# A change to a kernel

A Trainium2 kernel in Tile. Each change is traced through the code before it is run; then its result is given, and at the end why.

## The inputs

From the reference program:

~~~python
D_MODEL = 1024
BATCH = 1
SEQ = 512
DEPTH = 1
HEAD_DIM = 64
N_HEADS = D_MODEL // HEAD_DIM
N_MOBA = N_HEADS // 4
N_FOX = (N_HEADS - N_MOBA) // 2
N_DIL = N_HEADS - N_MOBA - N_FOX
N_ALIBI = N_MOBA + N_DIL
MOBA_BLOCK = 256
MOBA_TOPK = 3
MOBA_QCHUNK = 32
FOX_QBLOCK = 128
DIL_PAIRS = ((128, 1), (512, 4), (2048, 16))
DIL_BLOCK = 128
D_FF = 4 * D_MODEL
QKV_COLS = 3 * D_MODEL
FOX_GATE_COLS = N_FOX * HEAD_DIM
N_IN_COLS = QKV_COLS + N_FOX + FOX_GATE_COLS
W_MOBA = N_MOBA * HEAD_DIM
W_FOX = N_FOX * HEAD_DIM
ATTN_SCALE = HEAD_DIM ** -0.5
EPS = 1e-6
NEG_INF = -1e30
kernel_name = "hymba_moba_fox_dilated_block"
_drawn_inputs = setup_inputs
def setup_inputs(seed: int = 0) -> dict:
    key = jax.random.key(seed)
    ks = jax.random.split(key, 11)
    f32 = jnp.float32
    return {
        "x": jax.random.normal(ks[0], (BATCH, SEQ, D_MODEL), f32),
        "attn_norm": 1.0 + 0.02 * jax.random.normal(ks[1], (DEPTH, D_MODEL), f32),
        "w_in": jax.random.normal(ks[2], (DEPTH, D_MODEL, N_IN_COLS), f32) * D_MODEL ** -0.5,
        "b_forget": 2.0 + 0.5 * jax.random.normal(ks[3], (DEPTH, N_FOX), f32),
        "q_gain": 1.0 + 0.02 * jax.random.normal(ks[4], (DEPTH, N_HEADS, HEAD_DIM), f32),
        "k_gain": 1.0 + 0.02 * jax.random.normal(ks[5], (DEPTH, N_HEADS, HEAD_DIM), f32),
        "out_gain": 1.0 + 0.02 * jax.random.normal(ks[6], (DEPTH, D_MODEL), f32),
        "w_out": jax.random.normal(ks[7], (DEPTH, D_MODEL, D_MODEL), f32) * D_MODEL ** -0.5,
        "mlp_norm": 1.0 + 0.02 * jax.random.normal(ks[8], (DEPTH, D_MODEL), f32),
        "w_up": jax.random.normal(ks[9], (DEPTH, D_MODEL, D_FF), f32) * D_MODEL ** -0.5,
        "w_down": jax.random.normal(ks[10], (DEPTH, D_FF, D_MODEL), f32) * D_FF ** -0.5,
    }
def setup_inputs(seed=0):
    import zlib
    import numpy as np
    out = dict(_drawn_inputs(seed))
    spreads = {}
    factors = {'q_gain': 5.286, 'k_gain': 5.007, 'out_gain': 3.959, 'mlp_norm': 3.796}
    for name, (base, spread) in spreads.items():
        noise = np.random.default_rng([zlib.crc32(name.encode()), seed]).standard_normal(out[name].shape)
        drawn = base * np.exp(spread * noise) if base else spread * noise
        out[name] = __import__('jax').numpy.asarray(drawn.astype(out[name].dtype))
    for name, factor in factors.items():
        out[name] = (out[name] * factor).astype(out[name].dtype)
    return out
~~~

## The kernel

This version passes the check below.

~~~python
import math
from contextlib import ExitStack
from functools import partial
import numpy as np
import concourse.bass as bass
import concourse.tile as tile
from concourse import mybir
from concourse._compat import with_exitstack
F32 = mybir.dt.float32
F32R = mybir.dt.float32r
I32 = mybir.dt.int32
AF = mybir.ActivationFunctionType
ALU = mybir.AluOpType
AX = mybir.AxisListType
P = 128
D = 1024
S = 512
NT = S // P
NK = D // P
DH = 64
DFF = 4096
NFOX = 6
EPS = 1e-6
BIG = 1.0e30
WARM = 8
AHEAD = 2
STATS_AT = 20
N_MOBA, N_DIL = 4, 6
DIL_PAIRS = ((128, 1), (512, 4), (2048, 16))
HEADS = list(range(0, 4)) + list(range(10, 16)) + list(range(4, 10))
GROUPS = ((0, 4, 0), (4, 10, 5), (10, 16, 2))
FOX0 = 10
IN_CHUNKS = (
    ("qk", 0), ("v", 0), ("qk", 1), ("v", 1), ("qk", 2), ("v", 2), ("qk", 3), ("v", 3), ("g", 0),
)
def chunk_columns(kind, i):
    if kind == "qk":
        return [(m * D + DH * h, DH) for m in range(2) for h in HEADS[4 * i : 4 * i + 4]]
    if kind == "v":
        forget = [(3 * D, NFOX)] if i == 2 else []
        return [(2 * D + DH * h, DH) for h in HEADS[4 * i : 4 * i + 4]] + forget
    return [(3 * D + NFOX, NFOX * DH)]
class Stream:
    RAW_BUFS = {"wraw": 3, "ublk": 5}
    def __init__(self, nc, raw_pools, split_pool, ahead):
        self.nc, self.raw_pools, self.split_pool = nc, raw_pools, split_pool
        self.ahead = ahead
        self.pieces = []
        self.groups = []
        self.loads = []
        self.n_loaded = self.n_split = 0
        self.raw, self.parts = {}, {}
        self.busy = {"wraw": [], "ublk": []}
    def add(self, sources, width, gains=None, made=None, ring="wraw"):
        first = len(self.loads)
        for src in sources:
            self.loads.append((ring, src, width))
        count = 1 if made else sources[0].shape[1]
        g = dict(loads=list(range(first, len(self.loads))), count=count, width=width, gains=gains, made=made)
        self.groups.append(g)
        for j in range(count):
            self.pieces.append((len(self.groups) - 1, j))
        return len(self.groups) - 1
    def load_until(self, n):
        while self.n_loaded < min(n, len(self.loads)):
            ring, src, width = self.loads[self.n_loaded]
            if len(self.busy[ring]) >= self.RAW_BUFS[ring] or ring not in self.raw_pools:
                return
            count = src.shape[1]
            t = self.raw_pools[ring].tile([P, 1024], F32, name=ring)[:, : count * width]
            t = t.rearrange("p (c n) -> p c n", n=width)
            self.nc.sync.dma_start(t, src)
            self.raw[self.n_loaded] = t
            self.busy[ring].append(self.n_loaded)
            self.n_loaded += 1
    def release(self, i):
        self.raw.pop(i)
        self.busy[self.loads[i][0]].remove(i)
    def split_group(self, g):
        nc, group = self.nc, self.groups[g]
        if group["loads"]:
            self.load_until(group["loads"][-1] + 1)
        count, width = group["count"], group["width"]
        raw = group["made"]() if group["made"] else self.raw[group["loads"][0]]
        hi = self.split_pool.tile([P, 1024], F32R, name="whi")
        lo = self.split_pool.tile([P, 1024], F32R, name="wlo")
        self.parts[g] = (hi, lo)
        if group["made"]:
            hi, lo = (x.rearrange("p (k n) -> p k n", k=4) for x in (hi, lo))
        else:
            hi, lo = (x[:, : count * width].rearrange("p (c n) -> p c n", n=width) for x in (hi, lo))
        if group["gains"] is None:
            nc.scalar.copy(hi, raw)
            nc.vector.tensor_tensor(lo, raw, hi.bitcast(F32), op=ALU.subtract)
        else:
            for j, gain in enumerate(group["gains"]):
                nc.scalar.activation(hi[:, j], raw[:, j], AF.Copy, scale=gain)
                nc.vector.scalar_tensor_tensor(
                    lo[:, j], raw[:, j], gain, hi[:, j].bitcast(F32), op0=ALU.mult, op1=ALU.subtract
                )
        if not group["made"]:
            self.release(group["loads"][0])
    def split_until(self, n):
        n = min(n, len(self.pieces))
        while n and self.n_split <= self.pieces[n - 1][0]:
            self.split_group(self.n_split)
            self.n_split += 1
    def load_more(self, n):
        g = self.pieces[min(n, len(self.pieces)) - 1][0]
        last = max((x for h in self.groups[: g + 1] for x in h["loads"]), default=-1)
        self.load_until(last + 1)
    def take(self, i):
        self.split_until(i + 1 + self.ahead)
        self.load_more(i + 1 + self.ahead + 6)
        g, j = self.pieces[i]
        hi, lo = self.parts[g]
        w = self.groups[g]["width"]
        return hi[:, j * w : (j + 1) * w], lo[:, j * w : (j + 1) * w]
    def take_made(self, i):
        self.split_until(i + 1 + self.ahead)
        self.load_more(i + 1 + self.ahead + 6)
        return (x.rearrange("p (k n) -> p k n", k=4) for x in self.parts[self.pieces[i][0]])
@with_exitstack
def hymba_block(ctx: ExitStack, tc: tile.TileContext, a, out):
    nc = tc.nc
    PS = bass.MemoryType.PSUM
    const = ctx.enter_context(tc.tile_pool(name="const", bufs=1))
    small = ctx.enter_context(tc.tile_pool(name="small", bufs=2))
    raws = ctx.enter_context(tc.tile_pool(name="raws", bufs=3))
    splits = ctx.enter_context(tc.tile_pool(name="splits", bufs=3))
    psum = ctx.enter_context(tc.tile_pool(name="psum", bufs=4, space=PS))
    dram = ctx.enter_context(tc.tile_pool(name="dram", bufs=1, space=bass.MemoryType.DRAM))
    def bank(tag):
        return psum.tile([P, 512], F32, name=tag, tag=tag)
    gains = const.tile([P, 3, NK], F32, name="gains")
    ident = const.tile([P, P], F32, name="ident")
    identr = const.tile([P, P], F32R, name="identr")
    diag = const.tile([P, P], F32R, name="diag")
    ones = const.tile([P, P], F32, name="ones")
    w = Stream(nc, {"wraw": raws}, splits, AHEAD)
    def runs(src, ks, width, size, gains=None, alone=0):
        first, i = len(w.pieces), 0
        while i < len(ks):
            n = 1
            while i >= alone and n < size and i + n < len(ks) and ks[i + n] == ks[i] + n:
                n += 1
            g = None if gains is None else [gains[:, k : k + 1] for k in ks[i : i + n]]
            w.add([src[:, ks[i] : ks[i] + n, :]], width, gains=g)
            i += n
        return first
    in_first, out_first, down_first, up_first = [], {}, {}, {}
    for c in range(len(IN_CHUNKS)):
        src = a[f"w_in{c}"]
        n = src.shape[2]
        in_first.append(runs(src, list(range(NK)), n, 1024 // n, alone=0 if c else 2))
    OUT_ORDER = [(0, 0, (0, 1, 5, 6, 7)), (1, 0, (0, 1, 5, 6, 7)), (0, 1, (2, 3, 4)), (1, 1, (2, 3, 4))]
    for c, part, ks in OUT_ORDER:
        out_first[c, part] = runs(a["w_out"][c], ks, 512, 2, gains=gains[:, 1])
    up0_first = runs(a["w_up0"], list(range(NK)), 512, 2)
    def made(u, n):
        blocks = BLOCKS[n]
        def f():
            raw = [w.raw[up_load[u, b]] for b in blocks]
            if n in (1, 2, 4):
                t = raw[0]
            else:
                t = mlp_pools["sum"].tile([P, 4, 256], F32, name="wsum")
                if n == 5:
                    nc.vector.tensor_tensor(t, raw[0], raw[1], op=ALU.add)
                elif n == 6:
                    nc.vector.tensor_tensor(t, usum[u, 5], raw[0], op=ALU.subtract)
                elif n == 3:
                    nc.vector.tensor_tensor(t, raw[0], usum[u, 6], op=ALU.subtract)
                else:
                    nc.vector.tensor_tensor(t, raw[0], raw[1], op=ALU.subtract)
                usum[u, n] = t
            for b in blocks:
                if LAST[b] == n:
                    w.release(up_load[u, b])
            return t
        return f
    up_load, usum, mlp_pools = {}, {}, {}
    BLOCKS = {1: (0,), 5: (1, 2), 2: (3,), 6: (0,), 3: (3,), 7: (0, 1), 4: (2,)}
    LAST = {0: 7, 1: 7, 2: 4, 3: 3}
    PERIOD = (1, 5, "d00", 2, 6, "d01", 3, 7, "d10", 4, "d11")
    new = {1: (0,), 5: (1, 2), 2: (3,)}
    for u in range(1, 9):
        for what in PERIOD:
            if isinstance(what, str):
                c, p = int(what[1]), int(what[2])
                k = 4 * (u - 1) + 2 * p
                down_first[u - 1, c, p] = runs(a["w_down"][c], [k, k + 1], 512, 2)
            elif u < 8:
                up_first[u, what] = len(w.pieces)
                for b in new.get(what, ()):
                    up_load[u, b] = len(w.loads) + new[what].index(b)
                w.add([a["w_up"][u - 1, b] for b in new.get(what, ())], 256, made=made(u, what), ring="ublk")
    def product(first, ks, operands, banks_n, done, G=2):
        n = len(ks)
        acc = [None] * banks_n
        head, tail = list(range(min(G, n))), list(range(max(G, n - G), n))
        mid = [k for k in range(n) if k not in head and k not in tail]
        order = [(k, b) for b in range(banks_n) for k in head]
        order += [(k, b) for k in mid for b in range(banks_n)]
        order += [(k, b) for b in range(banks_n) for k in tail]
        if first == 0:
            wh, wl = w.take(0)
            acc = [bank("acc") for _ in range(banks_n)]
            for m in (0, 2, 1):
                for b in range(banks_n):
                    pairs, view = operands(ks[0], b, wh, wl)
                    lhs, rhs = pairs[m]
                    nc.tensor.matmul(view(acc[b]), lhsT=lhs, rhs=rhs, start=(m == 0), stop=False)
            order = [(k, b) for k, b in order if k > 0]
        for k, b in order:
            wh, wl = w.take(first + k)
            if acc[b] is None:
                acc[b] = bank("acc")
            pairs, view = operands(ks[k], b, wh, wl)
            dst = view(acc[b])
            for m, (lhs, rhs) in enumerate(pairs):
                nc.tensor.matmul(
                    dst, lhsT=lhs, rhs=rhs, start=(k == 0 and m == 0), stop=(k == n - 1 and m == 2)
                )
            if k == n - 1:
                done(b, acc[b])
            yield
    def rsqrt(y, v, n, t=None):
        t = small.tile([P, 32], F32, name="rs_t")[:, :n] if t is None else t
        nc.vector.tensor_scalar(
            y.bitcast(I32), v.bitcast(I32), -0.5, 1597463007.0, op0=ALU.mult, op1=ALU.add
        )
        for _ in range(3):
            nc.vector.scalar_tensor_tensor(t, y, -0.5, v, op0=ALU.mult, op1=ALU.mult)
            nc.vector.tensor_tensor(t, t, y, op=ALU.mult)
            nc.vector.scalar_tensor_tensor(y, t, 1.5, y, op0=ALU.add, op1=ALU.mult)
    p1 = ExitStack()
    xpool = p1.enter_context(tc.tile_pool(name="xpool", bufs=1))
    tokp = p1.enter_context(tc.tile_pool(name="tokp", bufs=5))
    att_stack = ExitStack()
    att = att_stack.enter_context(tc.tile_pool(name="att", bufs=2, side="right"))
    nc.vector.memset(ones, 1.0)
    warm = small.tile([P, 1], F32, name="warm", bufs=1)
    nc.scalar.activation(warm, ones[:, :1], AF.Ln)
    idle = bank("m")
    for _ in range(WARM):
        nc.tensor.matmul(idle[:, :P], lhsT=ones, rhs=ones, start=True, stop=True)
    nc.gpsimd.dma_start(gains, a["gains"])
    w.load_until(1)
    xh = xpool.tile([P, NK, S], F32R, name="xh")
    xl = xpool.tile([P, NK, S], F32R, name="xl")
    xsq = [tokp.tile([P, S], F32, name="qksq", bufs=2) for _ in range(2)]
    xraw = []
    for k in range(NK):
        xraw.append(att.tile([P, S], F32, name="xraw", tag=f"stk{k % 3}", bufs=3))
        (nc.sync if k else nc.scalar).dma_start(xraw[k], a["xT"][k * P : (k + 1) * P, :])
        w.load_until(min(k + 1, 3))
    for k in range(NK):
        raw, gain = xraw[k], gains[:, 0, k : k + 1]
        if k == 0:
            nc.vector.tensor_scalar(xh[:, k], raw, gain, None, op0=ALU.mult)
        else:
            nc.scalar.activation(xh[:, k], raw, AF.Copy, scale=gain)
        nc.vector.scalar_tensor_tensor(
            xl[:, k], raw, gain, xh[:, k].bitcast(F32), op0=ALU.mult, op1=ALU.subtract
        )
        w.split_until(min(k + 1, 3))
        if k % 4 == 0:
            nc.scalar.activation(xsq[k // 4], raw, AF.Square)
        else:
            sq = tokp.tile([P, S], F32, name="qkraw", bufs=5)
            nc.scalar.activation(sq, raw, AF.Square)
            (nc.gpsimd, nc.vector)[k // 4].tensor_tensor(xsq[k // 4], xsq[k // 4], sq, op=ALU.add)
    nc.scalar.dma_start(ident, a["ident"])
    mask = tokp.tile([P, S], F32, name="qkraw", bufs=5)[:, :P]
    nc.scalar.dma_start(mask, a["diag"])
    nc.vector.tensor_copy(diag, mask)
    bfb = const.tile([P, NFOX], F32, name="bfb")
    nc.scalar.dma_start(
        bfb, bass.AP(tensor=a["b_forget"].tensor, offset=a["b_forget"].offset, ap=[[0, P], [1, NFOX]])
    )
    ax = const.tile([P, NT], F32, name="ax")
    eax = const.tile([P, NT], F32, name="eax")
    rx = const.tile([P, NT], F32, name="rx")
    def x_stats():
        ps = bank("m")
        for t in range(NT):
            for m in range(2):
                nc.tensor.matmul(
                    ps[:, t : t + 1], lhsT=xsq[m][:, t * P : (t + 1) * P], rhs=ones[:, :1],
                    start=(m == 0), stop=(m == 1),
                )
        nc.vector.tensor_scalar(ax, ps[:, :NT], 1.0 / D, EPS, op0=ALU.mult, op1=ALU.add)
        nc.vector.tensor_scalar(eax, ax, EPS, None, op0=ALU.mult)
        rsqrt(rx, ax, NT)
    nc.vector.tensor_copy(identr, ident)
    o_grp = [att.tile([P, NT, (h1 - h0) * DH], F32, name=f"o{g}", bufs=1) for g, (h0, h1, _) in enumerate(GROUPS)]
    gsig = att.tile([P, NT, NFOX * DH], F32, name="gsig", bufs=1)
    qkst, vst = {}, {}
    cum_d = dram.tile([NFOX, S], F32, name="cum_d")
    def in_operands(n):
        def f(k, t, wh, wl):
            h = xh[:, k, t * P : (t + 1) * P]
            lo = xl[:, k, t * P : (t + 1) * P]
            return ((h, wh), (h, wl), (lo, wh)), lambda acc: acc[:, :n]
        return f
    def qk_done(i):
        state = {}
        def load_gain():
            qg = tokp.tile([P, 256], F32, name="qg", bufs=1)
            kg = tokp.tile([P, 256], F32, name="kg", bufs=1)
            for dst, name in ((qg, "q_gain"), (kg, "k_gain")):
                src = a[name]
                nc.scalar.dma_start(
                    dst, bass.AP(tensor=src.tensor, offset=src.offset + 256 * i, ap=[[0, P], [1, 256]])
                )
            tc.keep_in_program_order(
                nc.vector.scalar_tensor_tensor(kg, qg, -(DH**-0.5), kg, op0=ALU.mult, op1=ALU.mult)
            )
            return kg
        def done(t, acc):
            if t == 0:
                state["kg"] = load_gain()
                state["v"] = small.tile([P, NT, 8], F32, name="qkv")
            raw = tokp.tile([P, 512], F32, name="qkraw", bufs=5)
            sq = tokp.tile([P, 512], F32, name="qksq", bufs=2)
            nc.scalar.activation(sq, acc, AF.Square)
            nc.scalar.copy(raw, acc)
            nc.gpsimd.tensor_tensor(raw[:, 256:], raw[:, 256:], state["kg"], op=ALU.mult)
            ss = small.tile([P, 8], F32, name="qkss")
            nc.vector.tensor_reduce(ss, sq.rearrange("p (h d) -> p h d", d=DH), axis=AX.X, op=ALU.add)
            nc.vector.tensor_scalar(
                state["v"][:, t], ss, 1.0 / DH, eax[:, t : t + 1], op0=ALU.mult, op1=ALU.add
            )
            state[t] = raw.rearrange("p (h d) -> p h d", d=DH)
        def root():
            y = small.tile([P, NT, 8], F32, name="qky")
            rsqrt(y.rearrange("p a b -> p (a b)"), state["v"].rearrange("p a b -> p (a b)"), 32)
            state["y"] = y
        def norm(t):
            raw = state[t]
            nc.vector.tensor_tensor(
                raw, raw, state["y"][:, t].unsqueeze(2).broadcast_to([P, 8, DH]), op=ALU.mult
            )
            split = att.tile([P, 8, 2, DH], F32R, name="qks", bufs=5)
            nc.scalar.copy(split[:, :, 0], raw)
            nc.vector.tensor_tensor(split[:, :, 1], raw, split[:, :, 0].bitcast(F32), op=ALU.subtract)
            qkst[i, t] = split
        return done, root, norm
    fl = const.tile([P, NT, NFOX], F32, name="fl")
    def v_done(i):
        def done(t, acc):
            v = att.tile([P, 4, 2, DH], F32R, name="vs", bufs=8)
            av = acc[:, :256].rearrange("p (h d) -> p h d", d=DH)
            nc.scalar.activation(v[:, :, 0], av, AF.Copy, scale=rx[:, t : t + 1])
            nc.vector.scalar_tensor_tensor(
                v[:, :, 1], av, rx[:, t : t + 1], v[:, :, 0].bitcast(F32),
                op0=ALU.mult, op1=ALU.subtract,
            )
            vst[i, t] = v
            if i == 2:
                nc.vector.scalar_tensor_tensor(
                    fl[:, t], acc[:, 256 : 256 + NFOX], rx[:, t : t + 1], bfb, op0=ALU.mult, op1=ALU.add
                )
                if t == NT - 1:
                    forget()
        return done
    lf = const.tile([P, NT, NFOX], F32, name="lf")
    def forget():
        e = small.tile([P, NT, NFOX], F32, name="fe", bufs=1)
        nc.vector.scalar_tensor_tensor(e, fl, -1.0, fl, op0=ALU.mult, op1=ALU.min)
        nc.scalar.activation(e, e, AF.Exp)
        nc.scalar.activation(e, e, AF.Ln, bias=1.0)
        nc.vector.scalar_tensor_tensor(lf, fl, 0.0, e, op0=ALU.min, op1=ALU.subtract)
    def cumulate():
        pt = bank("m")
        for u in range(NT):
            nc.tensor.transpose(out=pt[:NFOX, u * P : (u + 1) * P], in_=lf[:, u], identity=ident)
        cum = small.tile([NFOX, S], F32, name="cum", bufs=1)
        one = ones[:NFOX, :1].broadcast_to([NFOX, S])
        nc.vector.tensor_tensor_scan(cum, one, pt[:NFOX], 0.0, op0=ALU.mult, op1=ALU.add)
        nc.gpsimd.dma_start(cum_d, cum)
    def g_done(t, acc):
        nc.scalar.activation(gsig[:, t], acc[:, : NFOX * DH], AF.Copy, scale=rx[:, t : t + 1])
    def gate():
        tc.keep_in_program_order(nc.scalar.activation(gsig, gsig, AF.Sigmoid))
    heads = {h: {} for h in range(16)}
    def bias_tiles(h):
        st = heads[h]
        if h >= FOX0:
            ck = att.tile([P, S], F32, name="ck")
            nc.gpsimd.dma_start(
                ck, bass.AP(tensor=cum_d.tensor, offset=cum_d.offset + S * (h - FOX0), ap=[[0, P], [1, S]])
            )
            st["b"] = ck
        else:
            b = att.tile([P, S], F32, name="alibi")
            nc.gpsimd.dma_start(b, a["alibi"][h])
            st["b"] = b
    def stack_step(h, which):
        def f():
            st = heads[h]
            i, j = divmod(h, 4)
            if which == 0:
                bias_tiles(h)
            ps = bank("m")
            for t in range(NT):
                src = qkst[i, t][:, 4 * which + j].rearrange("p a d -> p (a d)")
                nc.tensor.transpose(out=ps[:, t * P : (t + 1) * P].bitcast(F32R), in_=src, identity=identr)
            dst = att.tile([P, S], F32R, name=f"stk{which}", bufs=3)
            nc.scalar.copy(dst, ps)
            if which == 1:
                other = att.tile([P, S], F32R, name="stk2", bufs=3)
                nc.scalar.dma_start(other[:DH].bitcast(F32), dst[DH:].bitcast(F32))
                nc.scalar.dma_start(other[DH:].bitcast(F32), dst[:DH].bitcast(F32))
                st[2] = other
            st[which] = dst
        return f
    def s_step(h, i):
        def f():
            st = heads[h]
            n = (i + 1) * P
            ps = bank("m")
            for m in (1, 2):
                nc.tensor.matmul(
                    ps[:, :n], lhsT=st[0][:, i * P : (i + 1) * P], rhs=st[m][:, :n],
                    start=(m == 1), stop=(m == 2 and h < FOX0),
                )
            if h >= FOX0:
                nc.tensor.matmul(ps[:, n - P : n], lhsT=identr, rhs=diag, start=False, stop=True)
            if i == 0:
                st["mn"] = small.tile([P, NT], F32, name="mn", bufs=3)
                st["den"] = small.tile([P, NT], F32, name="den", bufs=3)
                st["p"] = {}
            mn = st["mn"][:, i : i + 1]
            bias = st["b"][:, :n] if h >= FOX0 else st["b"][:, S - n :]
            nc.vector.tensor_tensor_reduce(ps[:, :n], ps[:, :n], bias, 1.0, 3.0e38, ALU.add, ALU.min, mn)
            p = att.tile([P, n], F32, name=f"p{i}")
            nc.scalar.activation(p, ps[:, :n], AF.Exp, bias=mn, scale=-1.0, accum_out=st["den"][:, i : i + 1])
            st["p"][i] = p
        return f
    BANKS = (((0, 0), (0, 1), (0, 2), (0, 3)), ((1, 1), (1, 2), (1, 3)), ((2, 2), (2, 3), (3, 3)))
    def pt_step(h, b):
        def f():
            st = heads[h]
            ps = bank("m")
            for n, (j, i) in enumerate(BANKS[b]):
                nc.tensor.transpose(
                    out=ps[:, n * P : (n + 1) * P], in_=st["p"][i][:, j * P : (j + 1) * P], identity=ident
                )
            n = len(BANKS[b]) * P
            hi = att.tile([P, n], F32R, name=f"pth{b}", bufs=1)
            lo = att.tile([P, n], F32R, name=f"ptl{b}", bufs=1)
            nc.scalar.copy(hi, ps[:, :n])
            nc.vector.tensor_tensor(lo, ps[:, :n], hi.bitcast(F32), op=ALU.subtract)
            st["pt", b] = (hi, lo)
        return f
    def av_step(h, half):
        def f():
            st = heads[h]
            if half == 0:
                st["ot"] = bank("m")
            ot = st["ot"]
            blocks = (
                (0, st["pt", 0][half]), (1, st["pt", 1][half]),
                (2, st["pt", 2][half][:, :256]), (3, st["pt", 2][half][:, 256:384]),
            )
            for j, p in blocks:
                v = vst[h // 4, j][:, h % 4].rearrange("p a d -> p (a d)")
                nc.tensor.matmul(
                    ot[:, j * P :], lhsT=v, rhs=p, start=(half == 0 and j == 0), stop=(half == 1 and j == 3)
                )
            if half == 1:
                sb = att.tile([P, S], F32, name="ots")
                nc.scalar.copy(sb, ot)
                st["ots"] = sb
        return f
    def o_step(h):
        def f():
            st = heads[h]
            ps = bank("m")
            for i in range(NT):
                nc.tensor.transpose(out=ps[:, i * P : (i + 1) * P], in_=st["ots"][:, i * P : (i + 1) * P], identity=ident)
            s = small.tile([P, NT, DH], F32, name="osum")
            nc.vector.tensor_reduce(
                s, ps.rearrange("p (i a d) -> p i d a", a=2, d=DH), axis=AX.X, op=ALU.add
            )
            rd = small.tile([P, NT], F32, name="rden")
            nc.vector.reciprocal(rd, st["den"])
            g = 0 if h < 4 else 1 if h < 10 else 2
            c = (h - GROUPS[g][0]) * DH
            nc.gpsimd.tensor_tensor(
                o_grp[g][:, :, c : c + DH], s, rd.unsqueeze(2).broadcast_to([P, NT, DH]), op=ALU.mult
            )
            if h + 1 == GROUPS[g][1]:
                group_norm(g)
        return f
    yT = {0: [att.tile([P, 2, S], F32R, name=f"y0{m}", bufs=1) for m in "hl"]}
    def group_norm(g):
        o = o_grp[g]
        n = o.shape[2]
        ss = small.tile([P, NT], F32, name="oss")
        for t in range(NT):
            junk = att.tile([P, S], F32, name="ots")[:, :n]
            nc.scalar.activation(junk, o[:, t], AF.Square, accum_out=ss[:, t : t + 1])
        v = small.tile([P, NT], F32, name="ov")
        r = small.tile([P, NT], F32, name="orr")
        nc.vector.tensor_scalar(v, ss, 1.0 / n, EPS, op0=ALU.mult, op1=ALU.add)
        rsqrt(r, v, NT)
        for t in range(NT):
            if g == 2:
                nc.vector.scalar_tensor_tensor(
                    o[:, t], o[:, t], r[:, t : t + 1], gsig[:, t], op0=ALU.mult, op1=ALU.mult
                )
            else:
                nc.vector.tensor_scalar(o[:, t], o[:, t], r[:, t : t + 1], None, op0=ALU.mult)
    def y_transpose(g, t):
        n = o_grp[g].shape[2] // P
        ps = bank("m")
        for k in range(n):
            nc.tensor.transpose(out=ps[:, k * P : (k + 1) * P], in_=o_grp[g][:, t, k * P : (k + 1) * P], identity=ident)
        src = ps[:, : n * P].rearrange("p (k q) -> p k q", q=P)
        hi, lo = (y[:, :, t * P : (t + 1) * P] for y in yT[g])
        nc.scalar.copy(hi, src)
        nc.vector.tensor_tensor(lo, src, hi.bitcast(F32), op=ALU.subtract)
    LAG = {"qk": 2, "root": 3, "zero": 0.0, "each": 2.5, "v": 2.5, "f": 5, "stack": 5.5, "s": 3.5, "pt": 3, "av": 3, "free": 1, "cum": 7, "norm": 9}
    COST = {"stack": 0.25, "s": 0.3, "pt": 0.4, "av": 0.6, "o": 0.43, "y": 0.22, "f": 0.43, "root": 0.0, "norm": 0.0, "sig": 0.0}
    steps = []
    def step(key, fn, needs):
        steps.append((key, fn, needs))
    qk_parts = [qk_done(i) for i in range(4)]
    for h in range(16):
        if h % 4 == 0:
            i = h // 4
            step(("root", i, 0), qk_parts[i][1], [(("qk", i), "root")])
            for t in range(NT):
                step(("norm", i, t), partial(qk_parts[i][2], t), [(("root", i, 0), "zero")] + ([(("norm", i, t - 1), "each")] if t else []))
        for m in range(2):
            needs = [(("norm", h // 4, t), "qk") for t in range(NT)] + [(("s", h - 3, i), "free") for i in range(NT)]
            if h >= FOX0:
                needs.append((("f", 0, 0), "zero"))
            step(("stack", h, m), stack_step(h, m), needs)
        for i in range(NT):
            needs = [(("stack", h, m), "stack") for m in range(2)] + [(("pt", h - 2, b), "free") for b in range(3)]
            if h >= FOX0:
                needs.append((("f", 0, 0), "cum"))
            step(("s", h, i), s_step(h, i), needs)
        for b in range(3):
            needs = [(("s", h, i), "s") for i in {i for _, i in BANKS[b]}] + [(("av", h - 1, 1), "free")]
            step(("pt", h, b), pt_step(h, b), needs)
        for half in range(2):
            needs = [(("pt", h, b), "pt") for b in range(3)] + [(("v", h // 4), "v")]
            step(("av", h, half), av_step(h, half), needs)
        step(("o", h, 0), o_step(h), [(("av", h, 1), "av"), (("o", h - 1, 0), "free")])
        if h + 1 == GROUPS[0][1]:
            for t in range(NT):
                step(("y", 0, t), partial(y_transpose, 0, t), [(("o", h, 0), "norm")])
        if h == 15:
            step(("sig", 0, 0), gate, [(("s", 15, NT - 1), "zero"), (("g", 0), "zero")])
        if h == FOX0 - 2:
            step(("f", 0, 0), cumulate, [(("v", 2), "f")])
    clock = 0.0
    credit = 0.0
    issued = {}
    def eligible(s):
        for key, lag in s[2]:
            if key[1] >= 0:
                if key not in issued or issued[key] + LAG[lag] > clock:
                    return False
        return True
    def issue(s):
        nonlocal clock
        steps.remove(s)
        s[1]()
        clock += COST[s[0][0]]
        issued[s[0]] = clock
    def attend(rate, cost):
        nonlocal clock, credit
        clock += cost
        credit = min(credit + rate, 3.0)
        while credit >= 1.0:
            s = next((s for s in steps if eligible(s)), None)
            if s is None:
                return
            issue(s)
            credit -= 1.0 if COST[s[0][0]] else WEIGHT
    def attend_until(key):
        while key not in issued:
            issue(next((s for s in steps if eligible(s)), steps[0]))
    RATE, RATE2 = 1.2, 2.75
    TOKEN = 3 * 0.218
    WEIGHT = 0.25
    tokens = 0
    for c, (kind, i) in enumerate(IN_CHUNKS):
        done = {"g": lambda i: g_done, "qk": lambda i: qk_parts[i][0], "v": v_done}[kind](i)
        n = a[f"w_in{c}"].shape[2]
        for _ in product(in_first[c], list(range(NK)), in_operands(n), NT, done):
            tokens += 1
            if tokens == STATS_AT:
                x_stats()
            attend(RATE * n / 512, TOKEN * n / 512)
        issued[kind, i] = clock
    p1.close()
    xres = ctx.enter_context(tc.tile_pool(name="xres", bufs=1))
    x2 = xres.tile([P, NK, S], F32, name="x2")
    for k in range(0, NK, 2):
        nc.sync.dma_start(
            x2[:, k : k + 2], a["xT"][k * P : (k + 2) * P, :].rearrange("(k p) t -> p k t", p=P)
        )
    p2 = ExitStack()
    ypool = p2.enter_context(tc.tile_pool(name="ypool", bufs=1))
    for g in (1, 2):
        yT[g] = [ypool.tile([P, 3, S], F32R, name=f"y{g}{m}") for m in "hl"]
    y_at = {}
    for g, (h0, h1, k0) in enumerate(GROUPS):
        for k in range((h1 - h0) // 2):
            y_at[k0 + k] = (g, k)
    def out_operands(k, b, wh, wl):
        g, j = y_at[k]
        yh, yl = (y[:, j] for y in yT[g])
        wh, wl = wh[:, b * P : (b + 1) * P], wl[:, b * P : (b + 1) * P]
        return ((wh, yh), (wh, yl), (wl, yh)), lambda acc: acc
    def out_done(c, part):
        def done(b, acc):
            k = 4 * c + b
            dst = x2[:, k]
            nc.vector.tensor_tensor(dst, acc, dst, op=ALU.add)
            if part == 1:
                nc.scalar.activation(zf[:, k], dst, AF.Copy, scale=gains[:, 2, k : k + 1])
                nc.scalar.copy(zh[:, k], zf[:, k])
                nc.vector.tensor_tensor(zl[:, k], zf[:, k], zh[:, k].bitcast(F32), op=ALU.subtract)
                total = ssq[k // 4]
                if k % 4 == 0:
                    nc.scalar.activation(total, dst, AF.Square)
                else:
                    sq = zpool.tile([P, S], F32, name="sq", bufs=4)
                    nc.scalar.activation(sq, dst, AF.Square)
                    nc.gpsimd.dma_start(total, sq, accum_op=ALU.add)
        return done
    attend_until(("o", GROUPS[1][1] - 1, 0))
    for g, at in ((2, len(steps)), (1, 0)):
        for t in range(NT):
            step(("y", g, t), partial(y_transpose, g, t), [(("o", GROUPS[g][1] - 1, 0), "norm")])
            steps.insert(at + t, steps.pop())
    attend_until(("y", 1, NT - 1))
    for c, part, ks in OUT_ORDER[:2]:
        for _ in product(out_first[c, part], ks, out_operands, 4, out_done(c, part)):
            attend(RATE2, TOKEN)
    attend_until(("sig", 0, 0))
    attend_until(("y", 2, NT - 1))
    att_stack.close()
    mlp = ctx.enter_context(tc.tile_pool(name="mlp", bufs=1, side="right"))
    zh = mlp.tile([P, NK, S], F32R, name="zh")
    zl = mlp.tile([P, NK, S], F32R, name="zl")
    v2 = mlp.tile([P, S], F32, name="v2")
    rv = mlp.tile([P, S], F32, name="rv")
    mlp_pools["sum"] = ctx.enter_context(tc.tile_pool(name="wsums", bufs=2, side="right"))
    w.raw_pools["ublk"] = ctx.enter_context(tc.tile_pool(name="ublks", bufs=5, side="right"))
    zstack = ExitStack()
    zpool = zstack.enter_context(tc.tile_pool(name="zfp", bufs=1, side="right"))
    zf = zpool.tile([P, NK, S], F32, name="zf")
    ssq = [v2, rv]
    for c, part, ks in OUT_ORDER[2:]:
        for _ in product(out_first[c, part], ks, out_operands, 4, out_done(c, part)):
            pass
    p2.close()
    tp = ctx.enter_context(tc.tile_pool(name="tsums", bufs=1))
    HALF = S // 2
    lo4, hi4, t0, t1 = slice(0, 4), slice(4, 8), slice(0, HALF), slice(HALF, S)
    zop = {1: (zh[:, lo4, t0], zl[:, lo4, t0]), 2: (zh[:, hi4, t0], zl[:, hi4, t0]), 3: (zh[:, hi4, t1], zl[:, hi4, t1])}
    tsum = {}
    def t_sum(n):
        t = mlp_pools["sum"].tile([P, 4, HALF], F32, name="wsum")
        first, second = {
            5: (zf[:, lo4, t1], zf[:, lo4, t0]),
            6: (zf[:, hi4, t1], tsum.get(5)),
            4: (zf[:, hi4, t0], tsum.get(6)),
            7: (zf[:, hi4, t1], zf[:, lo4, t1]),
        }[n]
        nc.vector.tensor_tensor(t, first, second, op=ALU.subtract)
        tsum[n] = t
        if n == 4:
            hi, lo = zh[:, lo4, t1], zl[:, lo4, t1]
        else:
            hi, lo = (tp.tile([P, 4, HALF], F32R, name=f"t{n}{m}") for m in "hl")
        zop[n] = (hi, lo)
        return n
    def t_split(n):
        hi, lo = zop[n]
        nc.scalar.copy(hi, tsum[n])
        nc.vector.tensor_tensor(lo, tsum[n], hi.bitcast(F32), op=ALU.subtract)
    def x2_stats():
        ps = bank("m")
        for m in range(2):
            nc.tensor.matmul(ps, lhsT=ones, rhs=ssq[m], start=(m == 0), stop=(m == 1))
        nc.vector.tensor_scalar(v2, ps, 1.0 / D, EPS, op0=ALU.mult, op1=ALU.add)
    def scale_x2(k):
        nc.vector.tensor_tensor(x2[:, k], x2[:, k], v2, op=ALU.mult)
    h_at = {}
    def h_tiles(u):
        for p in range(2):
            h_at[u, p] = [hp.tile([P, 2, S], F32R, name=f"h{m}{p}", bufs=2) for m in "hl"]
    def square(c, hi, lo, rows=None):
        nc.vector.scalar_tensor_tensor(c, c, 0.0, c, op0=ALU.max, op1=ALU.mult)
        if rows is not None:
            nc.vector.tensor_tensor(c, c, rows, op=ALU.mult)
        nc.scalar.copy(hi, c)
        nc.vector.tensor_tensor(lo, c, hi.bitcast(F32), op=ALU.subtract)
    def up_operands(k, f, wh, wl):
        wh, wl = wh[:, f * P : (f + 1) * P], wl[:, f * P : (f + 1) * P]
        return ((wh, zh[:, k]), (wh, zl[:, k]), (wl, zh[:, k])), lambda acc: acc
    def up_done(f, acc):
        c = hp.tile([P, S], F32, name="c", bufs=3)
        nc.scalar.copy(c, acc)
        hi, lo = h_at[0, f // 2]
        square(c, hi[:, f % 2], lo[:, f % 2])
    slots = {}
    def up_product(u, n):
        wh, wl = w.take_made(up_first[u, n])
        bh, bl = zop[n]
        slot, first = {1: ("x", True), 6: ("x", False), 7: ("x", False), 4: ("x", False),
                       5: ("v", True), 3: ("v", False), 2: ("y", True)}[n]
        if first:
            slots[slot] = bank("m")
        acc = slots[slot]
        for f in range(2):
            for j in range(4):
                lh, ll = (x[:, j, f * P : (f + 1) * P] for x in (wh, wl))
                for m, (lhs, rhs) in enumerate(((lh, bh[:, j]), (lh, bl[:, j]), (ll, bh[:, j]))):
                    nc.tensor.matmul(
                        acc[:, f * HALF : (f + 1) * HALF], lhsT=lhs, rhs=rhs,
                        start=first and (f, j, m) == (0, 0, 0), stop=(f, j, m) == (1, 3, 2), skip_group_check=True,
                    )
        up_parts(u, n, acc)
    kept = {}
    def keep(name, acc):
        kept[name] = hp.tile([P, S], F32, name=f"m{name}", bufs=1)
        nc.scalar.copy(kept[name], acc)
    def up_parts(u, n, acc):
        add = {2: (1, 0, t0), 3: (6, 0, t1), 7: (5, 1, t1), 4: (None, 1, t0)}
        if n in (1, 5, 6):
            keep(n, acc)
            return
        other, p, cols = add[n]
        c = hp.tile([P, S], F32, name="c", bufs=3)
        if other is None:
            nc.scalar.copy(c, acc)
        else:
            nc.vector.tensor_tensor(c, acc, kept[other], op=ALU.add)
        hi, lo = (x[:, :, cols] for x in h_at[u, p])
        rows = rv[:, cols].unsqueeze(1).broadcast_to([P, 2, HALF]) if u == 7 else None
        square(c.rearrange("p (f t) -> p f t", f=2), hi, lo, rows)
    down_acc = {}
    def down_item(q, c, p):
        hi, lo = h_at[q, p]
        first = down_first[q, c, p]
        if p == 0:
            down_acc[c] = [None] * 4
        for b in range(4):
            if p == 0:
                down_acc[c][b] = bank("acc")
            acc = down_acc[c][b]
            for k in range(2):
                wh, wl = (x[:, b * P : (b + 1) * P] for x in w.take(first + k))
                for m, (lhs, rhs) in enumerate(((wh, hi[:, k]), (wh, lo[:, k]), (wl, hi[:, k]))):
                    nc.tensor.matmul(acc, lhsT=lhs, rhs=rhs, start=(p, k, m) == (0, 0, 0), stop=(p, k, m) == (1, 1, 2))
            if p == 1:
                down_done(q, c, b, acc)
    def down_done(q, c, b, acc):
        rows, dst = out[(4 * c + b) * P : (4 * c + b + 1) * P, :], x2[:, 4 * c + b]
        n = 2 if (q, c, b) == (7, 1, 3) else 1
        for m in range(n):
            cols = slice(m * S // n, (m + 1) * S // n)
            nc.vector.tensor_tensor(dst[:, cols], acc[:, cols], dst[:, cols], op=ALU.add)
            if q == 6:
                nc.vector.tensor_tensor(dst, dst, rv, op=ALU.mult)
            if q == 7:
                (nc.sync, nc.scalar)[m].dma_start(rows[:, cols], dst[:, cols])
    for n, _ in enumerate(product(up0_first, list(range(NK)), up_operands, 4, up_done)):
        if n in (8, 13, 18):
            m = {8: 5, 13: 6, 18: 7}[n]
            t_sum(m), t_split(m)
        if n == 20:
            t_sum(4)
            zstack.close()
            hp = ctx.enter_context(tc.tile_pool(name="hp", bufs=1, side="right"))
            h_tiles(0)
    t_split(4)
    for u in range(1, 9):
        if u < 8:
            h_tiles(u)
        if u == 5:
            tc.keep_in_program_order(nc.vector.reciprocal(rv, v2))
        for what in PERIOD:
            if isinstance(what, str):
                down_item(u - 1, int(what[1]), int(what[2]))
            elif u < 8:
                up_product(u, what)
            if u == 1 and what == 5:
                x2_stats()
            if u == 1 and what in (2, 6):
                for k in range(4):
                    scale_x2(k + (4 if what == 6 else 0))
def bias_tables():
    n = N_MOBA + N_DIL
    slopes = np.exp2(np.float32(-8.0) * np.arange(1, n + 1, dtype=np.float32) / np.float32(n)).astype(np.float32)
    d = np.arange(P)[:, None] + (S - P) - np.arange(S)[None, :]
    count = sum(((d >= 0) & (d <= w) & (d % r == 0)).astype(np.int64) for w, r in DIL_PAIRS)
    out = np.empty((n, P, S), np.float32)
    for h in range(N_MOBA):
        out[h] = np.where(d >= 0, slopes[N_DIL + h] * d.astype(np.float32), BIG)
    logs = np.log(np.maximum(count, 1)).astype(np.float32)
    for h in range(N_DIL):
        out[N_MOBA + h] = np.where(count > 0, slopes[h] * d.astype(np.float32) - logs, BIG)
    return out
def tiles_of(m, width):
    r, c = m.shape
    return np.ascontiguousarray(m.reshape(r // P, P, c // width, width).transpose(2, 1, 0, 3))
def kernel(x, attn_norm, w_in, b_forget, q_gain, k_gain, out_gain, w_out, mlp_norm, w_up, w_down):
    import concourse.bacc as bacc
    from concourse.bass_utils import run_bass_kernel_spmd
    x, w_in = np.asarray(x)[0], np.asarray(w_in)[0]
    up = tiles_of(np.asarray(w_up)[0], 512)
    arrays = {
        "xT": np.ascontiguousarray(x.T),
        "gains": np.ascontiguousarray(
            np.stack([np.asarray(g)[0].reshape(NK, P) for g in (attn_norm, out_gain, mlp_norm)]).transpose(2, 0, 1)
        ),
        "b_forget": np.ascontiguousarray(np.asarray(b_forget)[0]),
        "q_gain": np.ascontiguousarray(np.asarray(q_gain)[0][HEADS].reshape(-1)),
        "k_gain": np.ascontiguousarray(np.asarray(k_gain)[0][HEADS].reshape(-1)),
        "w_out": tiles_of(np.asarray(w_out)[0], 512),
        "w_up0": up[0],
        "w_up": np.ascontiguousarray(
            np.stack(
                [up[1:, :, 4 * kh : 4 * kh + 4, 256 * fh : 256 * fh + 256] for kh, fh in ((0, 0), (0, 1), (1, 1), (1, 0))],
                axis=1,
            )
        ),
        "w_down": tiles_of(np.asarray(w_down)[0], 512),
        "alibi": bias_tables(),
        "ident": np.eye(P, dtype=np.float32),
        "diag": np.where(np.arange(P)[None, :] > np.arange(P)[:, None], BIG, 0.0).astype(np.float32),
    }
    for c, (kind, i) in enumerate(IN_CHUNKS):
        cols = np.concatenate([w_in[:, s : s + n] for s, n in chunk_columns(kind, i)], axis=1)
        arrays[f"w_in{c}"] = tiles_of(cols, cols.shape[1])[0]
    nc = bacc.Bacc("TRN2", target_bir_lowering=False, num_devices=1)
    feeds, aps = {}, {}
    for name, v in arrays.items():
        feeds[f"in_{name}"] = v
        aps[name] = nc.dram_tensor(f"in_{name}", v.shape, mybir.dt.from_np(v.dtype), kind="ExternalInput").ap()
    out = nc.dram_tensor("out_y", (D, S), F32, kind="ExternalOutput").ap()
    with tile.TileContext(nc) as tc, tc.manual_schedule(engines={mybir.EngineType.PE}):
        hymba_block(tc, aps, out)
    r = run_bass_kernel_spmd(nc, [feeds], core_ids=[0])
    return np.ascontiguousarray(r.results[0]["out_y"].reshape(D, S).T).reshape(1, S, D)
~~~

## The check

Each version is built for the chip and then run in the instruction-level simulator with its race detector on. The run must end, and the outputs must be finite and agree with the reference within bounds. A version can fail by a data race, a semaphore race, a deadlock, NaN or inf, wrong values, a read of memory that it has not written, or a refusal by the build. The simulator fills memory that was never written with NaN and refuses most reads of bytes that still belong to an earlier tile. Tile gives a tile its slot at its first write; tiles of one tag take their slots in the order in which the code first writes them, while other ready work may be reordered; a deadlock over slots is found when the kernel is built.

## Change 1, to the kernel above

~~~diff
--- before.py
+++ after.py
@@ -24,7 +24,7 @@
 BIG = 1.0e30
 WARM = 8
 AHEAD = 2
-STATS_AT = 20
+STATS_AT = 24
 N_MOBA, N_DIL = 4, 6
 DIL_PAIRS = ((128, 1), (512, 4), (2048, 16))
 HEADS = list(range(0, 4)) + list(range(10, 16)) + list(range(4, 10))
@@ -245,11 +245,18 @@
     idle = bank("m")
     for _ in range(WARM):
         nc.tensor.matmul(idle[:, :P], lhsT=ones, rhs=ones, start=True, stop=True)
-    nc.gpsimd.dma_start(gains, a["gains"])
+    nc.scalar.dma_start(gains, a["gains"])
     w.load_until(1)
     xh = xpool.tile([P, NK, S], F32R, name="xh")
     xl = xpool.tile([P, NK, S], F32R, name="xl")
     xsq = [tokp.tile([P, S], F32, name="qksq", bufs=2) for _ in range(2)]
+    def square_x(k):
+        if k % 4 == 0:
+            nc.scalar.activation(xsq[k // 4], xraw[k], AF.Square)
+        else:
+            sq = tokp.tile([P, S], F32, name="qkraw", bufs=5)
+            nc.scalar.activation(sq, xraw[k], AF.Square)
+            nc.vector.tensor_tensor(xsq[k // 4], xsq[k // 4], sq, op=ALU.add)
     xraw = []
     for k in range(NK):
         xraw.append(att.tile([P, S], F32, name="xraw", tag=f"stk{k % 3}", bufs=3))
@@ -265,12 +272,11 @@
             xl[:, k], raw, gain, xh[:, k].bitcast(F32), op0=ALU.mult, op1=ALU.subtract
         )
         w.split_until(min(k + 1, 3))
-        if k % 4 == 0:
-            nc.scalar.activation(xsq[k // 4], raw, AF.Square)
-        else:
-            sq = tokp.tile([P, S], F32, name="qkraw", bufs=5)
-            nc.scalar.activation(sq, raw, AF.Square)
-            (nc.gpsimd, nc.vector)[k // 4].tensor_tensor(xsq[k // 4], xsq[k // 4], sq, op=ALU.add)
+        if k >= 3:
+            square_x(k - 3)
+    for k in range(NK - 3, NK):
+        square_x(k)
+    nc.vector.tensor_tensor(xsq[0], xsq[0], xsq[1], op=ALU.add)
     nc.scalar.dma_start(ident, a["ident"])
     mask = tokp.tile([P, S], F32, name="qkraw", bufs=5)[:, :P]
     nc.scalar.dma_start(mask, a["diag"])
@@ -285,11 +291,9 @@
     def x_stats():
         ps = bank("m")
         for t in range(NT):
-            for m in range(2):
-                nc.tensor.matmul(
-                    ps[:, t : t + 1], lhsT=xsq[m][:, t * P : (t + 1) * P], rhs=ones[:, :1],
-                    start=(m == 0), stop=(m == 1),
-                )
+            nc.tensor.matmul(
+                ps[:, t : t + 1], lhsT=xsq[0][:, t * P : (t + 1) * P], rhs=ones[:, :1], start=True, stop=True
+            )
         nc.vector.tensor_scalar(ax, ps[:, :NT], 1.0 / D, EPS, op0=ALU.mult, op1=ALU.add)
         nc.vector.tensor_scalar(eax, ax, EPS, None, op0=ALU.mult)
         rsqrt(rx, ax, NT)
@@ -395,7 +399,7 @@
             st["b"] = ck
         else:
             b = att.tile([P, S], F32, name="alibi")
-            nc.gpsimd.dma_start(b, a["alibi"][h])
+            (nc.sync if h < 2 else nc.gpsimd).dma_start(b, a["alibi"][h])
             st["b"] = b
     def stack_step(h, which):
         def f():
~~~

### Trace

1. The diff, hunk by hunk.
 - `STATS_AT` goes from 20 to 24: the token at which `x_stats()` is traced, so when `ax`, `eax` and `rx` are written.
 - The `gains` load moves from the gpsimd to the scalar queue: const tile [128, 3, 8].
 - New helper `square_x(k)`: tiles `xsq` (tag `qksq`, bufs=2), `sq` (tag `qkraw`, bufs=5), `xraw[k]` (tags `stk0..2`, bufs=3). All its adds are on VectorE.
 - The squares run three trips late, with a tail loop, then `xsq[0] += xsq[1]`.
 - `x_stats` uses one matmul per t, from `xsq[0]`, start and stop both True, into a bank of tag `m`.
 - The `alibi` load goes to sync for h = 0 and 1: tile [128, 512], tag `alibi`, bufs=2.

2. `gains` on the scalar queue. The destination is an SBUF tile and the dtype is F32 on both sides, so there is no cast, which the Trainium skill's DMA page allows only from GpSimd. Its readers (among them `tensor_scalar` on xh[:, 0] and the activation scales) are traced after the load and depend on it through the tile. The neighbour on that queue is the xraw[0] load, which needs nothing from it. Closed.

3. Does the late square cover every k, and does `xraw` live long enough?
 - k = 3 calls `square_x(0)`, which first-writes xsq[0] by an activation. k = 4, 5 and 6 call 1, 2 and 3, each writing a fresh `sq` and adding it. k = 7 calls `square_x(4)`, which first-writes xsq[1].
 - The tail, range(5, 8), calls 5, 6 and 7. So indices 0..7 each occur once, with initialisation at 0 and 4.
 - `xraw` was fully filled by the earlier loop. Tag stk0 holds k = 0, 3, 6; stk1 holds 1, 4, 7; stk2 holds 2, 5. At most three tiles meet bufs=3, so no load waits on a delayed square.
 - `sq` tiles: six, then `mask`, over five slots. Each `sq` is freed by the VectorE add right after it, and that add needs nothing later in the program.
 Closed, with no slot cycle.

4. The merge and the new matmul. `nc.vector.tensor_tensor(xsq[0], xsq[0], xsq[1], op=ALU.add)` adds in place on equal [128, 512] tiles with partition start 0. Both were written in step 3. The matmul takes lhsT [128, 128] from xsq[0] and `ones[:, :1]`, both F32, and writes column t of a fresh bank. Each column is a complete group with start=True. The next column's start clears bits, not data, as the Trainium skill's PSUM page states, and nothing accumulates onto column t later. The sum over both halves equals the old two-matmul sum up to rounding. Closed.

5. `alibi` on sync. For h = 0 and 1 the two slots of the tag are first fills, so the load has no earlier occupant to wait for. It is an HWDGE plain copy, F32 to F32. The weight loads behind it on that queue do not feed the slot it needs. Closed.

6. `STATS_AT = 24`. Where does token 24 fall relative to `done`? The first chunk is ("qk", 0), with `in_first[0]` = 0 because `w.pieces` is empty at that point. `product` is called with n = 8, banks_n = 4, G = 2.
 - head = [0, 1], tail = [6, 7], mid = [2, 3, 4, 5].
 - Since `first == 0`, the k = 0 matmuls are issued outside the loop without a yield, and `order` drops them.
 - The remainder is (1, b) for b = 0..3, four items; then mid, 4 × 4 = 16 items; then the tail per bank: (6,0), (7,0), (6,1), (7,1), (6,2), (7,2), (6,3), (7,3).
 - Tokens 1 to 4 are k = 1 and tokens 5 to 20 are k = 2..5. Token 21 is (6,0), 22 is (7,0), 23 is (6,1), 24 is (7,1). The total is 28.
 The old constant 20 is thus exactly the last mid item, ahead of every finishing item.

7. When does `done` run? Inside the loop, `if k == n - 1: done(b, acc[b])` stands before `yield`. So `done(0)` is traced before token 22 is counted, and `done(1)` before token 24 is counted. The caller then does `tokens += 1` and `if tokens == STATS_AT: x_stats()`. With 24, `x_stats()` is traced after both `done(0)` and `done(1)`. With 20 it came before either.

8. What does `done` read? For qk it runs `nc.vector.tensor_scalar(state["v"][:, t], ss, 1.0 / DH, eax[:, t : t + 1], op0=ALU.mult, op1=ALU.add)`. So t = 0 reads `eax[:, 0:1]` and t = 1 reads `eax[:, 1:2]`. Who writes `eax`? It is made by `eax = const.tile([P, NT], F32, name="eax")` with no fill. Its only write is `nc.vector.tensor_scalar(eax, ax, EPS, None, op0=ALU.mult)` inside `x_stats`. No earlier line names it.

9. Could scheduling put the write first? Tile tracks dependencies in traced order. The read traced earlier becomes a reader that the later write must follow, never a consumer of that write. Moreover a tile receives its slot at its first write, so at these two reads `eax` has no written contents at all. Only t = 2 and t = 3 (tokens 26 and 28) come after `x_stats`. The reads for t = 0 and 1 therefore meet unwritten memory on every schedule.

10. Remaining place: the `qksq` slots in the new order. `done(0)` and `done(1)` each want a `qksq` slot before `x_stats`. xsq[1] is freed by the merge, so `done(0)` takes that slot. `done(1)` can reuse it after `done(0)`'s `tensor_reduce`, which depends only on the square. xsq[0] stays held until the matmuls. So the merge does make room for the later position, and no slot cycle forms here. It does nothing for `eax`.

11. Forecast. The late squares, the merge, the single matmul and the two queue moves all close. The moved `x_stats` does not: two of the four qk epilogues of the first chunk read `eax` ahead of its sole writer. That is certain by the token count. If the bytes were read they would be the NaN fill, but the read itself is met before any NaN could travel. The expected first failure is the read of never-written memory.

Verdict before the run: it reads memory that it has not written, or goes out of bounds (chance of passing: 3 in 100).

### Result

The version read memory that it had not written, or went out of bounds.

~~~text
RuntimeError: Attempt to read data for sbuf tensor eax_183 (id: 42) accessed memory that's uninitialized
~~~

## Trying a fix

Steps 7 to 9 found this fault: the message names `eax_183`, the tile `eax` whose only write stands in `x_stats`. `STATS_AT = 24` set it off. This repair traces `x_stats` before `done(0)`, so 21 is the latest token.

~~~diff
--- before.py
+++ after.py
@@ -25,5 +25,5 @@
 WARM = 8
 AHEAD = 2
-STATS_AT = 24
+STATS_AT = 21
 N_MOBA, N_DIL = 4, 6
 DIL_PAIRS = ((128, 1), (512, 4), (2048, 16))
~~~

Token 21 is (6, 0), so `x_stats` is traced before the (7, 0) item calls `done(0)`, and all four reads of `eax` follow its write. The `qksq` slots are the new point to weigh: `done(0)` may use the slot freed by the merge, `done(1)` the one freed by the stats matmuls, neither in a cycle. The late squares need only loaded tiles. A slot or ordering fault hidden behind the first message remains a small risk. Chance of passing: 94 in 100.

The patched version passed the check.

The pass confirms that `x_stats` at token 21 writes `eax` before all four reads, and that the late squares, merge, single matmul and queue moves pass together; none was tested alone, and the patched version was not run on a chip. The patch cures the order but gives up three of the four tokens of delay. Tracing `x_stats` before `done(0)` is not the only possible repair: 24 could be kept, for instance, by moving the `eax` step of `done` into `root`, which would keep four `qkss` tiles alive where `small` gives two slots (not run).

## Why change 1 failed

Tile derives dependencies in traced order, so a write traced later cannot feed an earlier read; the two runs agree with this. Before the change, the statistics were traced at the last middle item of chunk 0, ahead of every epilogue.

A chip would be exposed too: it would add whatever bytes stood in SBUF to the variance for token blocks 0 and 1 of the first chunk, heads 0 to 3, so the q and k norms there would depend on those bytes (not run).

The trace in hindsight. Steps 6 to 9 decided it, and they hold: token numbering, `done` before `yield`, the read of `eax`, its single writer.

The first message settles step 9, that the bytes had no writer, and left the closures of steps 2 to 5 untested beyond the stop. The patched version keeps all of those hunks and passed, so the two queue moves, the late squares, the merge and the single matmul with `start=True, stop=True` are borne out together. Step 10 weighed epilogues traced before `x_stats`, an order that only the failed version has. That version was stopped by a read in the simulator, after the build in which a deadlock over slots would have been found, so the absence of a `qksq` slot cycle is borne out; the values computed in that order are not.

To carry over. When a constant decides at which generator item a producer is traced, number the items and check whether consumer callbacks run before the yield, so that the producer precedes the first reader of each of its tiles.
